# A change to a kernel

A Trainium2 kernel in raw Bass. Each change is traced through the code before it is run; then its result is given, and at the end why.

## The inputs

From the reference program:

~~~python
D_MODEL = 1024
BATCH = 1
SEQ = 512
DEPTH = 2
A_HEADS = 8
HEAD_DIM = 64
A_WIDTH = A_HEADS * HEAD_DIM
IDX_HEADS = 4
IDX_DIM = 64
TOPK_MAX = 256
Q_BLOCK = 128
ATTN_SCALE = HEAD_DIM ** -0.5
IDX_SCALE = (IDX_DIM ** -0.5) * (IDX_HEADS ** -0.5)
ROPE_THETA = 500000.0
ROT_DIM = HEAD_DIM // 4
B_HEADS = 4
B_DK = 32
B_DV = 64
B_KWIDTH = B_HEADS * B_DK
B_VWIDTH = B_HEADS * B_DV
GATE_RANK = 16
GATE_TAU = 16.0
CHUNK = 64
POOL_WINDOWS = (2, 4, 8, 16)
C_GROUPS = 4
C_GROUP_DIM = 64
C_WIDTH = C_GROUPS * C_GROUP_DIM
MIX_WIDTH = A_WIDTH + B_VWIDTH + C_WIDTH
SPLIT_SIZES = (
    A_WIDTH, A_WIDTH, A_WIDTH,
    IDX_HEADS * IDX_DIM, IDX_DIM, IDX_HEADS,
    B_KWIDTH, B_KWIDTH, B_VWIDTH, B_VWIDTH,
    GATE_RANK,
    C_WIDTH,
)
IN_WIDTH = sum(SPLIT_SIZES)
D_FF = 2816
CONV_WIDTH = 3
EPS = 1e-6
DEPTH_2 = 4
GRID_W = 64
CTX_LEN = 256
N_MIXERS = 3
MIX_WIDTH_2 = D_MODEL
A_HEADS_2 = 16
A_KV_HEADS = 4
A_GROUP = A_HEADS_2 // A_KV_HEADS
WIN_H = 8
WIN_W = 16
def setup_inputs(seed=0):
    out = dict(first_inputs(seed))
    for name, value in second_inputs(seed + 1).items():
        if name != "x":
            out[name + "_2"] = value
    return out
def setup_inputs(seed=0):
    import zlib
    import numpy as np
    out = dict(_drawn_inputs(seed))
    spreads = {}
    factors = {'b_gate': 8.0,
     'gla_norm_g': 5.83,
     'conv_b': 6.623,
     'final_norm_g': 2.865,
     'norm_g_2': 8.0,
     'ada_b_2': 7.922,
     'a_q_g_2': 8.0,
     'a_k_g_2': 8.0,
     'b_q_g_2': 8.0,
     'b_k_g_2': 8.0,
     'b_rpb_2': 8.0,
     'c_q_g_2': 8.0,
     'c_k_g_2': 8.0,
     'c_lam_q1_2': 64.0,
     'c_lam_k1_2': 64.0,
     'c_lam_q2_2': 7.657,
     'c_lam_k2_2': 8.0,
     'c_subln_g_2': 8.0}
    for name, (base, spread) in spreads.items():
        noise = np.random.default_rng([zlib.crc32(name.encode()), seed]).standard_normal(out[name].shape)
        drawn = base * np.exp(spread * noise) if base else spread * noise
        out[name] = __import__('jax').numpy.asarray(drawn.astype(out[name].dtype))
    for name, factor in factors.items():
        out[name] = (out[name] * factor).astype(out[name].dtype)
    return out
~~~

## The kernel

This version passes the check below. Parts that the changes do not touch are left out, as marked.

~~~python
from contextlib import ExitStack, contextmanager
import numpy as np
import concourse.bass as bass
from concourse import mybir
ALU = mybir.AluOpType
ACT = mybir.ActivationFunctionType
AX_X = mybir.AxisListType.X
F32 = mybir.dt.float32
F32R = mybir.dt.float32r
I32 = mybir.dt.int32
ds = bass.ds
P = 128
D = 1024
KD = D // P
S = 512
CTX = 256
N = S + CTX
# ... lines 18 to 23 left out
A_W, IDX_H = 512, 4
PAIRS1 = A_W // P
KEEP = 128
B_H, B_DK, B_DV = 4, 32, 64
SUB = 32
NSUB = S // SUB
# ... lines 30 to 32 left out
T_Q, T_K, T_QI, T_KI, T_QB, T_KB, T_RB, T_GL, T_U, T_ALL = 0, 4, 8, 10, 11, 12, 13, 15, 16, 18
V_B, V_WI, V_ALL = 512, 768, 772
LEAD_TILES = (T_KI, T_QI, T_QI + 1)
LATER_TILES = (*range(T_Q, T_Q + 4), *range(T_K, T_K + 4), T_GL, T_QB, T_KB, T_RB, T_RB + 1, T_U, T_U + 1)
# ... lines 37 to 40 left out
SLOT, RING = KD * P, 4
# ... lines 42 to 50 left out
C_ID, C_ONE, C_ALL = 0, P, 2 * P
# ... lines 52 to 76 left out
    at = nc.next_id()
    sems = [nc.alloc_semaphore(name=f"{name}_{at}", num=num) for name, num in zip(names, turns.next(), strict=False)]
# ... lines 79 to 82 left out
def sbuf(nc, mem, name, shape, dtype=F32):
    return mem.enter_context(nc.sbuf_tensor(f"{name}_{nc.next_id()}", shape, dtype))
class Chain:
    def __init__(self, engine, sem):
        self.engine, self.sem, self.n = engine, sem, 0
# ... lines 88 to 111 left out
def split_low(nc, pool, M, WS, pos, count, high, split, after=lambda j: None):
# ... lines 113 to 124 left out
        last = pe.matmul(out, a(i), b(j), start=start and n == 0, stop=stop and n == 2)
# ... lines 126 to 131 left out
class SquareSum:
# ... lines 133 to 135 left out
        self.nc, self.M, self.n, self.sq, self.added = nc, M, n, sq, added
# ... lines 137 to 145 left out
    def add(self, dve, k):
        dve.wait_ge(self.squared, k + 1)
        total, square = self.added[:, :self.n], self.sq[:, k % 2, :self.n]
# ... lines 149 to 169 left out
    def sum_parts_and_spread(self, pe):
        summed, rooted, inverted = self.ends
# ... lines 172 to 181 left out
    def lay_roots(self, dve):
        summed, rooted, inverted = self.ends
# ... lines 184 to 189 left out
    def sum_and_spread(self, pe):
        summed, rooted, inverted = self.ends
# ... lines 192 to 198 left out
    def root(self, act):
        summed, rooted, inverted = self.ends
        act.wait_ge(summed, 1)
        column_root(self.nc, self.M, self.n).then_inc(rooted, 1)
    def invert(self, dve):
        summed, rooted, inverted = self.ends
        dve.wait_ge(rooted, 1)
        self.nc.vector.reciprocal(self.M.rstd[:, 0:self.n // P], self.M.rstd[:, 0:self.n // P]).then_inc(inverted, 1)
class PassageSum(SquareSum):
# ... lines 208 to 218 left out
        v, M, pars = self.nc.vector, self.M, self.pars
# ... lines 220 to 270 left out
    def sum_and_spread(self, pe):
        M = self.M
        summed, rooted, inverted = self.ends
        pe.wait_ge(self.squares_added, KD - 1)
        for squares, pair in ((self.added, M.pairs[:, 0:2]), (self.weighted, M.pairs[:, 1:3])):
# ... lines 276 to 288 left out
    def root(self, act):
        M, s = self.M, self.nc.scalar
        summed, rooted, inverted = self.ends
# ... lines 292 to 296 left out
    def invert(self, dve):
        summed, rooted, inverted = self.ends
        dve.wait_ge(rooted, 1)
        self.nc.vector.reciprocal(self.M.rstd[:, 0:QT], self.M.rstd[:, 0:QT]).then_inc(inverted, 1)
        dve.wait_ge(rooted, 2)
        self.nc.vector.reciprocal(self.M.x_rstd[:], self.M.x_rstd[:])
def column_sums(pe, M, squares, bank, start, stop):
    for m in range(squares.shape[1] // P):
        last = pe.matmul(M.ps[:, bank + m, 0:1], squares[:, m * P:(m + 1) * P], M.const[:, C_ONE:C_ONE + 1],
                         start=start, stop=stop)
# ... lines 307 to 318 left out
class Residual:
    SEMS = "const2_loaded", "ones_loaded"
    def __init__(self, nc, M, const2, const2_dram, ones_at):
        self.nc, self.M, self.const2, self.dram, self.ones_at = nc, M, const2, const2_dram, ones_at
# ... lines 323 to 332 left out
    def spread(self, pe, scaled):
# ... lines 334 to 336 left out
    def scale(self):
        M = self.M
        for k in range(KD):
            self.nc.vector.scalar_tensor_tensor(M.xT[:, k, 0:S], M.xT[:, k, 0:S], M.fg[:, k:k + 1], root_columns(M, S),
                                                ALU.mult, ALU.mult)
class NormedInput:
    SEMS = "scaled", "input_high", "low_even", "low_odd", "part_high", "part_low"
    def __init__(self, nc, M, n, gains, shifts, h, sems, by_parts=False):
        self.nc, self.M, self.n, self.gains, self.shifts, self.h = nc, M, n, gains, shifts, h
# ... lines 346 to 349 left out
    def scale(self, dve, k):
        if k >= 4 + self.ahead:
            dve.wait_ge(self.low[k % 2], (k - 4) // 2 + 1 - self.ahead * (k % 2 == 0))
        elif k == 4:
            dve.wait_ge(self.part_low, 2)
        for (a, b), gain in zip(segments(self.n), self.gains):
            self.nc.vector.scalar_tensor_tensor(self.h[:, k % 4, a:b], self.M.xT[:, k, a:b], gain[:, k:k + 1],
                                                self.root[:, a:b], ALU.mult, ALU.mult).then_inc(self.scaled, 1)
# ... lines 358 to 411 left out
def start(nc, M, stream, x, const, const1, final_g, cond, positions, params):
# ... lines 413 to 417 left out
    with ExitStack() as mem:
# ... lines 419 to 421 left out
        with stage(nc, M.turns, "head_split", "pos_loaded", "rate_loaded", "cond_loaded", "identity_loaded", "rest_loaded",
# ... lines 423 to 426 left out
            ones_set, reduced, squared, eps_set, paired, summed, rooted, inverted = sems[7:15]
# ... lines 428 to 443 left out
            def _(pe):
                def sums(k):
                    for m in range(QT):
                        last = pe.matmul(M.ps[:, m, 0:1], squares[:, k, m * P:(m + 1) * P], M.ones[:, 0:1],
                                         start=k == 0, stop=k == KD - 2)
                    return last
# ... lines 450 to 469 left out
            def _(dve):
                def add_pair(k):
                    dve.wait_ge(squared, k + 2)
                    nc.vector.tensor_tensor(squares[:, k, :], squares[:, k, :], squares[:, k + 1, :], ALU.add
                                            ).then_inc(paired, 1)
# ... lines 475 to 491 left out
                nc.vector.reciprocal(M.rstd[:, 0:QT], M.rstd[:, 0:QT]).then_inc(inverted, 1)
            @block.scalar
            def _(act):
# ... lines 495 to 501 left out
                act.wait_ge(summed, 1)
# ... lines 503 to 510 left out
def in_projection(nc, M, stream, first, pos, h):
    scale = (64 ** -0.5) * (IDX_H ** -0.5)
# ... lines 513 to 515 left out
    with ExitStack() as mem:
# ... lines 517 to 525 left out
        with stage(nc, M.turns, *LOADED, "high", "split", "multiplied", "evicted", "gates_copied", "act_copied", "cos_part",
# ... lines 527 to 636 left out
            def _(act):
# ... lines 638 to 651 left out
                for j in range(S_IN):
# ... lines 653 to 665 left out
                    if tiles_at <= j < values_at:
                        n = j - tiles_at
                        gate = T_RB <= LATER_TILES[n] < T_RB + 2
                        nc.scalar.activation(M.prj[:, LATER_TILES[n], :], M.ps[:, n % 3, :],
                                             ACT.Silu if gate else ACT.Copy,
                                             scale=B_DK ** -0.5 if LATER_TILES[n] == T_QB else 1.0
# ... lines 672 to 674 left out
                    if j == values_at - 1:
# ... lines 676 to 678 left out
                        nc.scalar.activation(soft[:], soft[:], ACT.Exp, scale=-1.0).then_inc(log_step, 1)
                        act.wait_ge(log_step, 2)
                        nc.scalar.activation(soft[:], soft[:], ACT.Ln, bias=1.0).then_inc(log_done, 1)
                    if j == S_IN - 3:
                        act.wait_ge(decay_step, 2)
                        nc.scalar.activation(M.eb[:], decay[:], ACT.Exp, scale=1 / TAU).then_inc(eb_done, 1)
                        act.wait_ge(decay_step, 3)
                        nc.scalar.activation(kd[:], soft[:], ACT.Exp, scale=1 / TAU).then_inc(eb_done, 1)
# ... lines 687 to 778 left out
def linear_stage(nc, M, stream, first, pos, n, consume, scratch=None, source=None, KC=KD,
                 out=None, next_par=None):
# ... lines 781 to 876 left out
class Modulation:
    SEMS = (*LOADED, "row_done", "row_copied", "columns_done")
    def __init__(self, nc, M, row, index, stream, first, pos, sems, banks, columns):
        self.nc, self.M, self.index, self.stream, self.first, self.pos = nc, M, index, stream, first, pos
        self.loaded, (self.row_done, self.row_copied, self.columns_done) = sems[:RING], sems[RING:]
        self.banks, self.columns = banks, columns
        self.row = row
# ... lines 884 to 886 left out
    def products(self, pe, slots):
        for j in slots:
# ... lines 889 to 895 left out
            for i in range(2):
                strip = P // 4 * (2 * (j % 2) + i)
# ... lines 898 to 905 left out
    def turn(self, pe, groups=range(3 * KD // 4)):
# ... lines 907 to 935 left out
R, BLOCKS = 8, SUB // 8
class FarFactors:
    SEMS = "far_cleared", "far_diff", "far_exped", "far_done"
    def __init__(self, nc, M, mem):
        self.nc, self.M = nc, M
# ... lines 941 to 957 left out
    def exponentials(self, act):
        for a in range(BLOCKS):
            act.wait_ge(self.far_diff, a + 1)
            x = self.keys[:, a - 1, :, 0:a * R] if a else self.queries[:]
            self.nc.scalar.activation(x, x, ACT.Exp, scale=1 / TAU).then_inc(self.far_exped, 1)
# ... lines 963 to 973 left out
class MixedIn:
# ... lines 975 to 977 left out
    def __init__(self, nc, M, mem, index, stream, first, pos, far):
        self.nc, self.M, self.far = nc, M, far
        self.modulation_at = index, stream, first, pos
        sb = lambda name, shape: sbuf(nc, mem, name, shape)
        self.row = sb("row", [P, 3 * D])
# ... lines 983 to 1028 left out
class RowOperands:
    def __init__(self, nc, M, mem, n_queries, n_keys, q_tile, q_scale, k_tile, band=None):
        self.nc, self.n_keys, self.scale, self.band = nc, n_keys, q_scale, band
# ... lines 1032 to 1048 left out
        return self.nc.scalar.activation(self.q_part(s, 0, cols), self.queries(t, cols), ACT.Copy, scale=self.scale)
# ... lines 1050 to 1074 left out
    def scores(self, pe, out, s, s_keys, q0, keys):
        half = lambda hd: slice(64 * hd, 64 * hd + 64)
# ... lines 1077 to 1082 left out
class FirstRows:
# ... lines 1084 to 1086 left out
    def use(self, sems):
        (self.queries_high, self.queries_low, self.keys_high, self.keys_low, self.band_loaded,
         self.windowed, self.fronts_copied, self.cleared) = sems
    def highs(self, act):
        self.o.q_high(0, 0, self.q_cols).then_inc(self.queries_high, 1)
        self.o.k_high(0, 0, self.k_cols).then_inc(self.keys_high, 1)
    def lows(self, pool):
        pool.wait_ge(self.queries_high, 1)
        self.o.q_low_plain(0, 0, self.q_cols).then_inc(self.queries_low, 1)
        pool.wait_ge(self.keys_high, 1)
        self.o.k_low(0, 0, self.k_cols).then_inc(self.keys_low, 1)
    def query_low(self, dve):
        dve.wait_ge(self.queries_high, 1)
        self.o.q_low(0, 0, self.q_cols).then_inc(self.queries_low, 1)
# ... lines 1101 to 1104 left out
    def key_low(self, pool):
        pool.wait_ge(self.keys_high, 1)
        self.o.k_low(0, 0, self.k_cols).then_inc(self.keys_low, 1)
        pool.wait_ge(self.keys_low, 1)
    def copy_fronts(self, pool):
        pool.wait_ge(self.queries_low, 1)
        self.o.q_front(0).then_inc(self.fronts_copied, 1)
        pool.wait_ge(self.fronts_copied, 1)
    def add_windows(self, pool):
        self.o.clear_context().then_inc(self.cleared, 1)
        pool.wait_ge(self.band_loaded, 32)
        for hd in range(2):
            self.o.add_window(0, hd).then_inc(self.windowed, 1)
class Works:
    def __init__(self, groups, shared_keys=None):
        self.groups = groups
# ... lines 1121 to 1158 left out
def difference_attention(nc, M, W, operands, v_col, out, gate, minus):
    X, works, groups = W.X, W.works, W.groups
# ... lines 1161 to 1164 left out
    with ExitStack() as mem:
        prob, probT = sbuf(nc, mem, "prob", [P, 2 * ring, n_keys]), sbuf(nc, mem, "probT", [P, 2, n_keys // P, P])
        clamped, scaled = sbuf(nc, mem, "clamped", [P, 2, N]), sbuf(nc, mem, "scaled", [P, N])
        low, total, inv = (sbuf(nc, mem, name, [P, 2 * X]) for name in ("low", "total", "inv"))
# ... lines 1169 to 1174 left out
        summed = M.ps[:, 7, 0:P]
        half = lambda cols, i: (cols[1] * i // 2, cols[1] * (i + 1) // 2)
# ... lines 1177 to 1182 left out
        with stage(nc, M.turns, "scored", "maxed", "exped", "inverted", "weight_known", "combined", "turned",
                   "front_copied", "back_copied", "weighted", "raw_copied", "clamp_done", "squared", "reduced",
                   "queries_high", "queries_low", "keys_high", "keys_low") as (block, sems):
            (scored, maxed, exped, inverted, weight_known, combined, turned, front_copied, back_copied, weighted,
             raw_copied, clamp_done, squared, reduced, queries_high, queries_low, keys_high, keys_low) = sems
            @block.gpsimd
            def _(pool):
                for y in range(X + 3):
                    if y < X:
                        g, n = works[y][0] + 1, y - W.start[works[y][0]]
                        if g < len(groups):
                            p, q_cols, k_cols, _ = groups[g]
                            if n < 2:
                                pool.wait_ge(queries_high, g)
                                pool.wait_ge(combined, y + 1)
                                operands.q_low_plain(g % 2, p, half(q_cols, n)).then_inc(queries_low, 1)
                            elif n < 4:
                                pool.wait_ge(keys_high, g)
                                pool.wait_ge(combined, y + 1)
                                operands.k_low(g % 2, p, half(k_cols, n - 2)).then_inc(keys_low, 1)
# ... lines 1203 to 1210 left out
            def _(pe):
# ... lines 1212 to 1220 left out
                for x in range(X + 3):
                    if x < X:
                        g, p, m, keys, _ = works[x]
                        if g and W.opens(x):
                            pe.wait_ge(queries_low, 2 * g)
                            pe.wait_ge(keys_low, 2 * g)
# ... lines 1227 to 1249 left out
            def _(act):
                for x in range(X + 6):
# ... lines 1252 to 1258 left out
                    if x < X:
                        for hd in range(2):
# ... lines 1261 to 1264 left out
                            nc.scalar.activation(unit(x, hd), scores(x, hd), ACT.Exp, bias=low[:, u:u + 1],
                                                 accum_out=total[:, u:u + 1]).then_inc(exped, 1)
                    if 3 <= x < X + 3:
# ... lines 1268 to 1271 left out
                        nc.scalar.activation(M.prj[:, p, m * P // 2:m * P // 2 + P], summed, ACT.Copy,
                                             scale=inv[:, 2 * y:2 * y + 1]).then_inc(raw_copied, 1)
                    if x < X and works[x][0] + 1 < len(groups):
# ... lines 1275 to 1278 left out
                        if n == 1:
                            operands.k_high(g % 2, p, k_cols).then_inc(keys_high, 1)
                    if x - 4 in ends:
# ... lines 1282 to 1287 left out
                        nc.scalar.activation(far_part, raw(g), ACT.Square, scale=2.0 ** -70).then_inc(squared, 1)
            @block.vector
            def _(dve):
# ... lines 1291 to 1294 left out
                for x in range(X + 8):
# ... lines 1296 to 1298 left out
                    if 1 <= x <= X:
                        y = x - 1
                        dve.wait_ge(exped, 2 * y + 2)
                        nc.vector.reciprocal(inv[:, 2 * y:2 * y + 2], total[:, 2 * y:2 * y + 2]).then_inc(inverted, 1)
# ... lines 1303 to 1329 left out
        with stage(nc, M.turns, "vector_step", "mean_done", "rooted", "factor_done", "act_scaled", "dve_scaled", "out_turned",
# ... lines 1331 to 1333 left out
            half = per_pair // 2
# ... lines 1335 to 1388 left out
def attention_by_keys(nc, M, W, operands, v_col, out, gate=None, bias=None, side=None):
    X, works, groups = W.X, W.works, W.groups
# ... lines 1391 to 1398 left out
    with ExitStack() as mem:
        prob, probT = sbuf(nc, mem, "prob", [P, 4, n_keys]), sbuf(nc, mem, "probT", [P, 4, n_keys // P, P])
        low, total, inv = (sbuf(nc, mem, name, [P, 2 * X]) for name in ("low", "total", "inv"))
        turn_at = lambda x, hd, j: (M.ps[:, 4 + 2 * hd, j * P:j * P + P] if j < 4 else
                                    M.ps[:, 5, (hd * W.tail(x) + j - 4) * P:(hd * W.tail(x) + j - 3) * P])
        with stage(nc, M.turns, "scored", "maxed", "exped", "inverted", "turned", "turn_copied",
                   "dve_turn_copied", "weighted", "gate_applied", "gated", "queries_high", "queries_low", "keys_high",
                   "keys_low", "band0_loaded", "band1_loaded", "windowed", "fronts_copied", *(side.SEMS if side else ())) as (block, sems):
# ... lines 1407 to 1425 left out
            def _(pool):
                for g in range(1, len(groups)):
# ... lines 1428 to 1433 left out
                    if pool_queries:
                        pool.wait_ge(queries_high, g)
                        operands.q_low_plain(g % 2, p, q_cols).then_inc(queries_low, 1)
                        if g < banded:
                            pool.wait_ge(queries_low, g)
                            operands.q_front(g % 2).then_inc(fronts_copied, 1)
                    if W.loads[g]:
                        pool.wait_ge(keys_high, W.key_loads(g))
                        operands.k_low(W.key_slot[g], p, k_cols).then_inc(keys_low, 1)
# ... lines 1443 to 1445 left out
            def _(pe):
                for x in range(X + 2):
                    if x < X:
                        g, p, m, keys, _ = works[x]
                        if g and W.opens(x):
                            pe.wait_ge(queries_low, g)
                            if g < banded:
                                pe.wait_ge(fronts_copied, g)
                            if W.loads[g]:
                                pe.wait_ge(keys_low, W.key_loads(g))
# ... lines 1456 to 1498 left out
            def _(act):
                def exponential(x, hd):
# ... lines 1501 to 1504 left out
                    nc.scalar.activation(prob[:, u % 4, c0:c0 + n], W.scores(M, x, hd)[:, c0:c0 + n], ACT.Exp,
                                         bias=low[:, u:u + 1], scale=-1.0 if works[x][4] else 1.0,
                                         accum_out=total[:, u:u + 1]).then_inc(exped, 1)
# ... lines 1508 to 1514 left out
                for x in range(X + 1):
# ... lines 1516 to 1527 left out
                    if x < X and works[x][0] + 1 < len(groups):
# ... lines 1529 to 1535 left out
                        if n == min(1 if operands.band else 2, last - 1) and W.loads[g + 1]:
                            operands.k_high(W.key_slot[g + 1], p, k_cols).then_inc(keys_high, 1)
            @block.vector
            def _(dve):
                def invert(y):
                    dve.wait_ge(exped, 2 * y + 2)
                    nc.vector.reciprocal(inv[:, 2 * y:2 * y + 2], total[:, 2 * y:2 * y + 2]).then_inc(inverted, 1)
                for x in range(X + 3):
                    if 1 <= x < X and not W.double(x):
                        invert(x - 1)
                    if x >= 3:
                        p, m = works[x - 3][1:3]
                        dve.wait_ge(weighted, x - 2)
                        for c, t, n in pieces(m):
                            dst, summed = out[:, p, t:t + n], M.ps[:, 7, c:c + n]
                            if gate is None:
                                ins = nc.vector.tensor_copy(dst, summed)
                            else:
                                ins = nc.vector.tensor_tensor(dst, summed, M.prj[:, gate[0] + p, t:t + n], ALU.mult)
# ... lines 1555 to 1576 left out
                    if 1 <= x <= X and (x == X or W.double(x)):
                        invert(x - 1)
# ... lines 1579 to 1591 left out
                    if x < X and works[x][0] + 1 < len(groups) and not pool_queries and x - W.start[works[x][0]] == 2:
                        g = works[x][0] + 1
                        dve.wait_ge(queries_high, g)
                        operands.q_low(g % 2, groups[g][0], groups[g][1]).then_inc(queries_low, 1)
# ... lines 1596 to 1599 left out
        self.groups = groups
# ... lines 1601 to 1605 left out
        return [(t, i) for t in range(4) for i in range(2)] if n == NT else [(0, 0), (2, 0)]
    def units_at(self, g, j):
        if g + 1 == len(self.groups):
            return []
        units, n = self.units(g + 1), len(self.groups[g][4])
        at = range(1, n - 1) if n == NT else range(n)
        return [u for i, u in enumerate(units) if at[i * len(at) // len(units)] == j]
    def key_slot(self, g):
        return self.groups[g][0] // 4
def attention_by_columns(nc, M, C, operands, v_col, out, gate_tile):
    groups, steps = C.groups, C.steps
    G, T = len(groups), len(steps)
    half = lambda hd: slice(64 * hd, 64 * hd + 64)
    shape = lambda g: (groups[g][1], groups[g][2][1] - groups[g][2][0])
    place = lambda ap, g: ap.rearrange("p (t n) -> p t n", n=shape(g)[1])
    rows_of = lambda t, g: t[:, groups[g][0]:groups[g][0] + groups[g][1], slice(*groups[g][2])]
    q_at = lambda g, i: operands.qq[g % 2][:, i, 0:S]
# ... lines 1623 to 1640 stand in the diff
                        nc.gpsimd.tensor_tensor(place(q_at(g + 1, 1), g + 1), rows_of(M.prj, g + 1),
                                                place(q_at(g + 1, 0), g + 1), ALU.subtract).then_inc(queries_low, 1)
                    if s % 2:
                        pool.wait_ge(exped, 2 * (s + 1))
                        if s >= 5:
                            pool.wait_ge(summed, s // 2 - 1)
                        nc.gpsimd.tensor_tensor(pair[:, s // 2 % 2], prob[:, (s - 1) % 3], prob[:, s % 3], ALU.add
                                                ).then_inc(paired, 1)
                    if s == 1:
                        pool.wait_ge(keys_high, 1)
                        operands.k_low(1, groups[second][0], (0, N)).then_inc(keys_low, 1)
            @block.tensor
            def _(pe):
                def rank(g, unit, bank):
                    t, i = unit
                    if len(groups[g][4]) == NT:
                        pieces = [(0, t, 3 * P * i, 3 * P)]
                    else:
                        pieces = [(2 * P * x, t + x, S, 2 * P) for x in range(2)]
                    for c, q, k, n in pieces:
                        for hd in range(2):
                            last = pe.matmul(M.ps[:, bank + hd, c:c + n], q_at(g, 0)[half(hd), q * P:(q + 1) * P],
                                             operands.kk[C.key_slot(g)][half(hd), 0, k:k + n], start=True, stop=True)
                    last.then_inc(ranked, 1)
                def turn(g):
                    if len(groups[g][4]) == NT:
                        pe.wait_ge(lowered, g + 1)
                    else:
                        pe.wait_ge(maxed, C.units_before[g + 1])
                    pe.transpose(M.ps[:, 0, 0:P], low[:, g % 2, :], M.const[:, C_ID:C_ID + P]).then_inc(turned, 1)
                def score(s):
                    g, j = steps[s]
                    kb, kk = groups[g][4][j], operands.kk[C.key_slot(g)]
                    if j == 0 and g:
                        pe.wait_ge(queries_low, g)
                        if g == second:
                            pe.wait_ge(keys_low, 1)
# ... lines 1678 to 1680 left out
                    for n, (a, b) in enumerate(((0, 0), (1, 0), (0, 1))):
                        for hd in range(2):
                            pe.matmul(at(hd), kk[half(hd), a, kb * P:(kb + 1) * P], q_at(g, b)[half(hd), :],
                                      start=n == 0, stop=False)
                    if j == 0:
                        pe.wait_ge(shifted, g + 1)
                    for hd in range(2):
                        last = pe.matmul(at(hd), ones[half(hd), :], shift[half(hd), g % 2, :], start=False, stop=True)
                    last.then_inc(scored, 1)
                def weigh(s):
                    g, j = steps[s]
                    p, blocks = groups[g][0], groups[g][4]
                    kb, first, final = blocks[j], j == 0, j == len(blocks) - 1
                    pe.wait_ge(exped, 2 * (s + 1))
                    if first and g:
                        pe.wait_ge(gated, g)
                    for hd in range(2):
                        last = pe.matmul(M.ps[half(hd), 6, :], M.vtok[:, kb, v_col(p) + 64 * hd:v_col(p) + 64 * hd + 64],
                                  prob[:, s % 3, hd, :], start=first, stop=final)
                    last.then_inc(taken, 1)
                def total(q):
# ... lines 1702 to 1712 stand in the diff
                    rank(0, unit, 2 * (n % 3))
                    keep_running(pe, M, 1, 7)
# ... lines 1715 to 1720 stand in the diff
                    units = C.units_at(g, j)
                    for unit in units:
                        at = C.units_before[g + 1] + C.units(g + 1).index(unit)
                        if unit == C.units(g + 1)[0]:
                            pe.wait_ge(queries_high, g + 1)
                            pe.wait_ge(shifted, g + 1)
                            if g + 1 == second:
                                pe.wait_ge(keys_high, 1)
                        pe.wait_ge(maxed, at)
# ... lines 1730 to 1748 stand in the diff
                for s, (g, j) in enumerate(steps):
                    if j == 0 and g + 1 < G:
                        if g:
                            act.wait_ge(scored, s)
                        nc.scalar.copy(place(q_at(g + 1, 0), g + 1), rows_of(M.prj, g + 1)).then_inc(queries_high, 1)
                        if g == 0:
                            operands.k_high(1, groups[second][0], (0, N)).then_inc(keys_high, 1)
                    act.wait_ge(scored, s + 1)
                    if s >= 3:
                        act.wait_ge(taken, s - 2)
                        act.wait_ge(paired, (s - 3) // 2 + 1)
                    for hd in range(2):
                        nc.scalar.activation(prob[:, s % 3, hd, :], M.ps[:, 2 + 2 * (s % 2) + hd, :], ACT.Exp
                                             ).then_inc(exped, 1)
            @block.vector
            def _(dve):
                v = nc.vector
                def largest(g, unit, bank):
                    t, i = unit
                    n = C.units_before[g] + C.units(g).index(unit)
                    dve.wait_ge(ranked, n + 1)
                    if len(groups[g][4]) == NT:
                        dst, src = parts[:, g % 2, :, t, i], M.ps[:, bank:bank + 2, 0:3 * P]
                    else:
                        dst = low[:, g % 2, :].rearrange("p (h x) -> p h x", h=2)[:, :, t:t + 2]
                        src = M.ps[:, bank:bank + 2, :].rearrange("p h (x n) -> p h x n", n=2 * P)
                    v.tensor_reduce(dst, src, AX_X, ALU.max, negate=True).then_inc(maxed, 1)
                    if len(groups[g][4]) == NT and unit == C.units(g)[-1]:
                        dve.wait_ge(maxed, n + 1)
                        v.tensor_reduce(low[:, g % 2, :].rearrange("p (h x) -> p h x", h=2)[:, :, 0:4],
                                        parts[:, g % 2], AX_X, ALU.min).then_inc(lowered, 1)
                def lay_shift(g):
                    dve.wait_ge(turned, g + 1)
                    v.tensor_tensor(shift[:, g % 2, :].rearrange("p (t n) -> p t n", n=P),
                                    M.ps[:, 0, 0:P].unsqueeze(1).broadcast_to([P, 4, P]),
                                    pick[:].unsqueeze(2).broadcast_to([P, 4, P]), ALU.mult).then_inc(shifted, 1)
                def gate(g):
                    z = rows_of(out, g)
# ... lines 1787 to 1801 stand in the diff
                for n, unit in enumerate(C.units(0)):
                    largest(0, unit, 2 * (n % 3))
                dve.wait_ge(pick_made, 1)
                lay_shift(0)
                for s, (g, j) in enumerate(steps):
# ... lines 1807 to 1819 stand in the diff
    gates = M.prj[:, T_RB:T_RB + 2, :]
    half = lambda h: slice(64 * (h % 2), 64 * (h % 2) + 64)
    strip = lambda h: slice(B_DK * h, B_DK * (h + 1))
    wedges = ((0, R // 2, R // 2), (R // 2, R, R))
    with ExitStack() as mem:
        sb = lambda name, shape: sbuf(nc, mem, name, shape)
        pair = sb("pair", [P, BLOCKS, R, NSUB, R])
        sums, after, fade = sb("sums", [P, S]), sb("after", [P, B_DV, NSUB]), sb("fade", [P, B_DV, NSUB])
        gained = sb("gained", [P, B_DV, NSUB])
        att = sb("att", [P, QT, B_H, P])
        row = sb("row", [P, 3 * D])
        sq, heads, rstd = sb("sq_o", [P, 2, S]), sb("heads", [P, 2, S]), sb("rstd_o", [P, 2, QT, 2])
        with stage(nc, M.turns, "added", "gained_copied", "faded", "scanned", "cleared", "diff", "clamped", "exped", "times_k", "times_q",
                   "summed", "sums_copied", "att_summed", "att_copied", "out_done", "act_copied", "dve_copied", "squared",
                   "square_sum", "rooted", "inverted", "spread", "gated", "head_split",
                   *Modulation.SEMS) as (block_program, sems):
            (added, gained_copied, faded, scanned, cleared, diff, clamped, exped, times_k, times_q, summed, sums_copied,
             att_summed, att_copied, out_done, act_copied, dve_copied, squared, square_sum, rooted, inverted, spread,
             gated, head_split) = sems[:24]
            modulation = Modulation(nc, M, row, index, stream, first, pos, sems[24:], (6, 7), M.ps[:, 5, 0:6 * KD])
# ... lines 1840 to 1843 left out
            def _(pe):
                slots = lambda a, b: modulation.products(pe, range(a, b))
                columns = lambda a, b: modulation.turn(pe, range(a, b))
                def near_summed(a):
                    pe.wait_ge(times_q, 2 * (a + 1))
                    for i in range(R):
                        x = F_SUM + SUB - 1 - (a * R + i)
                        last = pe.matmul(subs(M.ps[:, 4, :])[:, :, a * R:(a + 1) * R], const1[:, x:x + P],
                                         pair[:, a, i], start=i == 0, stop=i == R - 1)
                    last.then_inc(summed, 1)
                def turned_with_far(m):
                    for h in range(B_H):
                        pe.matmul(M.ps[:, h, m * P:(m + 1) * P], sums[:, m * P:(m + 1) * P],
                                  ident[:, strip(h)].unsqueeze(1).broadcast_to([P, 4, SUB]), start=True, stop=False,
                                  skip_group_check=True)
                    for a in range(1, BLOCKS):
                        for h in range(B_H):
                            last = pe.matmul(subs(M.ps[:, h, m * P:(m + 1) * P])[:, :, a * R:(a + 1) * R],
                                             far.keys[strip(h), a - 1, 4 * m:4 * m + 4, :].rearrange(
                                                 "p c j -> p (c j)"),
                                             far.queries[strip(h), 4 * m:4 * m + 4, a - 1, :], start=False,
                                             stop=a == BLOCKS - 1, skip_group_check=True)
                    return last
                def weighted(m):
                    for h in range(B_H):
                        last = pe.matmul(M.ps[half(h), h, m * P:(m + 1) * P],
                                         M.vtok[:, m, V_B + B_DV * h:V_B + B_DV * (h + 1)], att[:, m, h, :],
                                         start=True, stop=False, skip_group_check=True)
                    for c in range(max(1, 4 * m), 4 * m + 4):
                        for h in range(B_H):
                            last = pe.matmul(M.ps[half(h), h, c * SUB:(c + 1) * SUB], after[strip(h), :, c - 1],
                                             far.q_state[strip(h), c * SUB:(c + 1) * SUB], start=False,
                                             stop=c % 4 == 3, skip_group_check=True)
                    return last
                for c in range(NSUB):
                    tokens = slice(SUB * (c % 4), SUB * (c % 4) + SUB)
# ... lines 1880 to 1924 left out
                for i in range(2):
# ... lines 1926 to 1929 left out
                    last.then_inc(spread, 1)
                columns(5, 6)
            @block_program.gpsimd
            def _(pool):
                g = nc.gpsimd
                g.memset(pair[:, :, 0:R // 2, :, R // 2:R], 0.0).then_inc(cleared, 1)
# ... lines 1936 to 1941 left out
            def _(act):
                rows = lambda g: modulation.copy_rows(act, range(g, g + 1))
                def near(a):
# ... lines 1945 to 1948 left out
                    for w, (i0, i1, n) in enumerate(wedges):
                        act.wait_ge(clamped, 2 * a + w + 1)
                        x = pair[:, a, i0:i1, :, 0:n]
                        nc.scalar.activation(x, x, ACT.Exp, scale=-1 / TAU).then_inc(exped, 1)
# ... lines 1953 to 1962 left out
                act.wait_ge(summed, BLOCKS)
                nc.scalar.copy(sums[:], M.ps[:, 4, :]).then_inc(sums_copied, 1)
# ... lines 1965 to 1968 left out
                for h in (1, 3):
                    nc.scalar.copy(heads[half(h), h // 2, :], M.ps[half(h), h, :]).then_inc(act_copied, 1)
# ... lines 1971 to 1976 left out
                nc.scalar.activation(rstd[:].rearrange("p i m x -> p (i m x)"), M.ps[:, 4, 0:4 * QT], ACT.Sqrt,
                                     bias=M.eps[:, 0:1], scale=1.0 / B_DV).then_inc(rooted, 1)
# ... lines 1979 to 1982 left out
            def _(dve):
# ... lines 1984 to 1993 left out
                for a in range(BLOCKS):
# ... lines 1995 to 1998 left out
                    if a == 0:
                        dve.wait_ge(cleared, 1)
# ... lines 2001 to 2014 left out
                for h in (0, 2):
                    v.tensor_copy(heads[half(h), h // 2, :], M.ps[half(h), h, :]).then_inc(dve_copied, 1)
# ... lines 2017 to 2024 left out
                for i in range(2):
                    dve.wait_ge(gated, i + 1)
                    dve.wait_ge(spread, i + 1)
                    v.tensor_tensor(M.hT[:, 4 + i, 0:S], gates[:, i, :], M.ps[:, i, :], ALU.mult)
                modulation.store(dve)
def feed_forward(nc, M, stream, first, pos, gains, glu, consume, next_par, passage=None):
    par = M.par
    with ExitStack() as mem:
# ... lines 2033 to 2037 left out
        with stage(nc, M.turns, *LOADED, "high", "split", "multiplied", "a_copied", "tap", "silu_done", "b_taken",
                   "cleared", "glu_high", "glu_split", "tile_taken", "par_loaded", *NormedInput.SEMS,
                   *PassageSum.SEMS) as (block, sems):
            loaded = sems[:RING]
            high, split, multiplied, a_copied, tap, silu_done, b_taken, cleared, glu_high, glu_split = sems[RING:RING + 10]
# ... lines 2043 to 2100 left out
            def _(act):
# ... lines 2102 to 2105 left out
                act.wait_ge(cleared, 1)
# ... lines 2107 to 2138 left out
            def _(dve):
# ... lines 2140 to 2142 left out
                nc.vector.memset(a[:, :, 0:2], 0.0).then_inc(cleared, 1)
                dve.wait_ge(cleared, 1)
# ... lines 2145 to 2238 left out
def values_projection(nc, M, stream, first, pos, gains, shifts, h, residual=None):
    cols = min(512, M.v_width)
    per, groups = SLOT // cols, M.v_width // cols
# ... lines 2242 to 2303 left out
def tiles_projection(nc, M, stream, first, pos, widths, q_tiles, z_tile, rope, const2, modulate_next, rows_ahead=None,
                     map_weight=None, residual=None):
    tiles = len(widths)
# ... lines 2307 to 2315 left out
    with ExitStack() as mem, stage(
# ... lines 2317 to 2323 left out
        loaded, sems = sems[:RING], sems[RING:]
        high, split, multiplied, evicted, squared, summed, rooted, inverted, spread, normed, gate_copied = sems[:11]
# ... lines 2326 to 2332 left out
        bank = lambda t: 2 * (t % 2)
# ... lines 2334 to 2369 left out
        def _(pe):
            def sum_rows(b):
# ... lines 2372 to 2379 left out
                last.then_inc(summed, 1)
            def spread_rows(i):
# ... lines 2382 to 2391 left out
                last.then_inc(spread, 1)
# ... lines 2393 to 2414 left out
        def _(act):
            for t in range(tiles):
# ... lines 2417 to 2423 left out
                if j == 2:
                    act.wait_ge(summed, len(batches))
                    for (a, b), used in zip(segments(N), (P, P if widths[0] == N else 2 * (z_tile - q_tiles) * 16)):
                        nc.scalar.activation(rows[0:used, a:b], M.ps[0:used, 4 + a // 512, 0:b - a], ACT.Sqrt,
                                             bias=M.eps[0:used, 0:1], scale=1.0 / HEAD).then_inc(rooted, 1)
                act.wait_ge(multiplied, KD * (t + 1))
                if t < z_tile:
                    nc.scalar.activation(M.prj[:, t, 0:n], flat(bank(t), n), ACT.Copy, scale=gain(t)
                                         ).then_inc(evicted, 1)
                    if t >= 6:
                        act.wait_ge(summed, (t - 6) // 4 + 1)
# ... lines 2435 to 2438 left out
                if j == 7:
                    act.wait_ge(spread, len(pairs))
# ... lines 2441 to 2447 left out
        def _(dve):
# ... lines 2449 to 2461 left out
            for a, b in segments(N):
                used = P if a == 0 or widths[0] == N else 2 * (z_tile - q_tiles) * 16
                nc.vector.reciprocal(rows[0:used, a:b], rows[0:used, a:b]).then_inc(inverted, 1)
# ... lines 2465 to 2471 left out
            for i, pair in enumerate(pairs):
                dve.wait_ge(spread, i + 1)
# ... lines 2474 to 2479 left out
        self.nc, self.M, self.lams, self.lambda_init, self.par = nc, M, lams, lambda_init, par
# ... lines 2481 to 2491 left out
        v, M = self.nc.vector, self.M
# ... lines 2493 to 2523 left out
def second_block(nc, M, stream, first, pars, const2_dram, bias_dram, lams, out):
    at = first
    latent = lambda m: (2 * m, ((0, 0, S), (S, S, CTX)), None)
    context = lambda m: (2 * m, ((S, 0, CTX),), None)
    with ExitStack() as two:
        sb = lambda name, shape: sbuf(nc, two, name, shape)
        const2 = M.const2 = sb("const2", [P, X_WIN])
        M.spreads = sbuf(nc, two, "spreads", [P, 4, P], F32R)
# ... lines 2532 to 2606 left out
def program(nc, x, positions, stream, params, const, const1, final_g, cond, ctx, params2, const2, bias_band,
            lams, out):
    with ExitStack() as mem:
        sb = lambda *spec: sbuf(nc, mem, *spec)
        M = Memory()
        M.turns = Turns(nc)
        x_all = sb("xT", [P, KD + 1, N])
        M.xT, M.x2 = x_all[:, 1:KD + 1, :], x_all[:, 0:KD, :]
        M.W = sb("W", [P, RING, SLOT])
        M.head = sb("head", [P, 2, SLOT], F32R)
        M.const = sb("const", [P, C_ALL])
        small = sb("small", [P, 2 * WHOLE])
        M.eps, M.fg, M.rstd = small[:, 0:1], small[:, 1:1 + KD], small[:, 1 + KD:1 + KD + NT]
        M.minus, M.sub_gain = small[:, 16:17], small[:, 17:18]
        M.gain, M.shift = (small[:, i:i + 2 * KD].rearrange("p (x k) -> p x k", k=KD) for i in (32, 48))
        M.fg_square, M.last_pair, M.x_rstd, M.eps_square = small[:, 64:72], small[:, 72:74], small[:, 74:78], small[:, 78:79]
        M.pairs = small[:, 80:83]
        M.mods = sb("mods", [P, LAYERS, 3 * KD, 2])
        pars = sb("par2", [P, LAYERS, R_ALL])
        M.ps = mem.enter_context(nc.psum_tensor("ps", [P, 8, 512], F32))
# ... lines 2627 to 2633 left out
        M.xT = M.x2
# ... lines 2635 to 2638 left out
def constants():
# ... lines 2640 to 2648 left out
    inv = np.float32(500000.0) ** (-np.arange(0, 16, 2, dtype=np.float32) / np.float32(16))
# ... lines 2650 to 2700 left out
def paired(w, axis):
# ... lines 2702 to 2736 left out
    row = np.arange(NEAR)[None, :] % ROWS - np.arange(P)[:, None] % ROWS + ROWS - 1
# ... lines 2738 to 2758 left out
def kernel(**inputs):
# ... lines 2760 to 2762 left out
    const, const1, const2 = constants()
# ... lines 2764 to 2793 left out
~~~

## The check

Each version is built for the chip and then run in the instruction-level simulator with its race detector on. The run must end, and the outputs must be finite and agree with the reference within bounds. A version can fail by a data race, a semaphore race, a deadlock, NaN or inf, wrong values, a read of memory that it has not written, or a refusal by the build. The simulator fills memory that was never written with NaN and refuses most reads of bytes that still belong to an earlier tile.

## Change 1, to the kernel above

~~~diff
--- before.py
+++ after.py
@@ -1623,18 +1623,23 @@
     second = [g for g in range(G) if C.key_slot(g)][0]
     with ExitStack() as mem:
         sb = lambda name, shape, *dtype: sbuf(nc, mem, name, shape, *dtype)
-        prob, inv = sb("prob", [P, 3, 2, S]), sb("inv", [P, S])
+        prob, inv, sides = sb("prob", [P, 3, 2, S]), sb("inv", [P, P]), sb("sides", [P, 2, 32])
         parts, low = sb("parts", [P, 2, 2, 4, 2]), sb("low", [P, 2, P])
         pair = sb("pair", [P, 2, 2, S])
         shift, ones, pick = sb("shift", [P, 2, S], F32R), sb("ones", [P, P], F32R), sb("pick", [P, 4])
         with stage(nc, M.turns, "ranked", "maxed", "lowered", "turned", "shifted", "scored", "exped", "taken", "gated",
                    "inverted", "scaled", "queries_high", "queries_low", "keys_high", "keys_low", "cleared", "ones_made",
-                   "pick_made", "paired", "summed") as (block, sems):
+                   "pick_made", "paired", "summed", "sides_cleared", "sides_made", "spread") as (block, sems):
             (ranked, maxed, lowered, turned, shifted, scored, exped, taken, gated, inverted, scaled, queries_high,
-             queries_low, keys_high, keys_low, cleared, ones_made, pick_made, paired, summed) = sems
+             queries_low, keys_high, keys_low, cleared, ones_made, pick_made, paired, summed,
+             sides_cleared, sides_made, spread) = sems
             @block.gpsimd
             def _(pool):
                 nc.gpsimd.memset(low[:], 0.0).then_inc(cleared, 1)
+                nc.gpsimd.memset(sides[:], 0.0).then_inc(sides_cleared, 1)
+                pool.wait_ge(sides_cleared, 1)
+                for hd in range(2):
+                    nc.gpsimd.memset(sides[:, hd, 16 * hd:16 * hd + 16], 1.0).then_inc(sides_made, 1)
                 for s, (g, j) in enumerate(steps):
                     if j == 0 and g + 1 < G:
                         pool.wait_ge(queries_high, g + 1)
@@ -1702,11 +1707,27 @@
                     g, j = steps[2 * q]
                     pe.wait_ge(paired, q + 1)
                     if j == 0 and g:
-                        pe.wait_ge(inverted, g)
+                        pe.wait_ge(scaled, g)
                     for hd in range(2):
-                        last = pe.matmul(M.ps[half(hd), 7, :], M.const[:, C_ONE:C_ONE + 64], pair[:, q % 2, hd, :],
-                                         start=j == 0, stop=j == len(groups[g][4]) - 2)
+                        for t in range(4):
+                            last = pe.matmul(M.ps[32 * t:32 * t + 32, 7, 0:P], sides[:, hd, :],
+                                             pair[:, q % 2, hd, t * P:(t + 1) * P], start=j == 0 and hd == 0,
+                                             stop=j == len(groups[g][4]) - 2 and hd == 1)
                     last.then_inc(summed, 1)
+                def spread_inverse(g):
+                    pe.wait_ge(inverted, g + 1)
+                    for t in range(4):
+                        for hd in range(2):
+                            c = C_ID + 32 * t + 16 * hd
+                            last = pe.matmul(M.ps[half(hd), 7, t * P:(t + 1) * P],
+                                             M.const[:, c:c + 1].broadcast_to([P, 64]), inv[:],
+                                             start=True, stop=True)
+                    last.then_inc(spread, 1)
+                def sums(s):
+                    if s >= 3 and s % 2:
+                        total(s // 2 - 1)
+                    if s - 2 in C.start[1:]:
+                        spread_inverse(C.start.index(s - 2) - 1)
                 for n, unit in enumerate(C.units(0)):
                     if n >= 3:
                         pe.wait_ge(maxed, n - 2)
@@ -1715,6 +1736,7 @@
                 turn(0)
                 keep_running(pe, M, 2, 7)
                 pe.wait_ge(ones_made, 1)
+                pe.wait_ge(sides_made, 2)
                 for s, (g, j) in enumerate(steps):
                     score(s)
                     n = len(groups[g][4])
@@ -1730,19 +1752,20 @@
                         rank(g + 1, unit, 0)
                         if unit == units[0] and s:
                             weigh(s - 1)
-                            if s >= 3 and s % 2:
-                                total(s // 2 - 1)
+                            sums(s)
                     if not units:
                         if j == n - 1 and n == NT and g + 1 < G:
                             turn(g + 1)
                         if s:
                             weigh(s - 1)
-                            if s >= 3 and s % 2:
-                                total(s // 2 - 1)
+                            sums(s)
                     if j == n - 1 and n < NT and g + 1 < G:
                         turn(g + 1)
                 weigh(T - 1)
+                if T - 2 in C.start[1:]:
+                    spread_inverse(G - 2)
                 total(T // 2 - 1)
+                spread_inverse(G - 1)
             @block.scalar
             def _(act):
                 nc.scalar.copy(ones[:], M.const[:, C_ONE:C_ONE + P]).then_inc(ones_made, 1)
@@ -1787,15 +1810,14 @@
                     dve.wait_ge(taken, C.start[g + 1])
                     v.tensor_tensor(z, place(M.ps[:, 6, :], g), rows_of(M.prj[:, gate_tile:, :], g), ALU.mult
                                     ).then_inc(gated, 1)
-                def divide(g):
+                def invert(g):
+                    dve.wait_ge(summed, C.start[g + 1] // 2)
+                    v.reciprocal(inv[:], M.ps[:, 7, 0:P]).then_inc(inverted, 1)
+                def scale(g):
                     z = rows_of(out, g)
-                    dve.wait_ge(summed, C.start[g + 1] // 2)
-                    if g:
-                        dve.wait_ge(scaled, g)
-                    v.reciprocal(inv[:], M.ps[:, 7, :]).then_inc(inverted, 1)
+                    dve.wait_ge(spread, g + 1)
                     dve.wait_ge(gated, g + 1)
-                    dve.wait_ge(inverted, g + 1)
-                    v.tensor_tensor(z, z, place(inv[:], g), ALU.mult).then_inc(scaled, 1)
+                    v.tensor_tensor(z, z, place(M.ps[:, 7, :], g), ALU.mult).then_inc(scaled, 1)
                 v.tensor_tensor(pick[:], M.const[:, C_ID:C_ID + 4], M.const[:, C_ID + 64:C_ID + 68], ALU.add
                                 ).then_inc(pick_made, 1)
                 dve.wait_ge(cleared, 1)
@@ -1807,13 +1829,18 @@
                     if j == 0 and g:
                         gate(g - 1)
                     if j == 1 and g:
-                        divide(g - 1)
+                        invert(g - 1)
+                    if s - 2 in C.start[1:]:
+                        scale(C.start.index(s - 2) - 1)
                     for unit in C.units_at(g, j):
                         largest(g + 1, unit, 0)
                     if j == len(groups[g][4]) - 1 and g + 1 < G:
                         lay_shift(g + 1)
                 gate(G - 1)
-                divide(G - 1)
+                if T - 2 in C.start[1:]:
+                    scale(G - 2)
+                invert(G - 1)
+                scale(G - 1)
 def gated_linear_attention(nc, M, far, index, stream, first, pos):
     par, const1, ident = M.par, M.const1, M.const[:, C_ID:C_ID + P]
     q, k, decay, eb, kd_tok = M.prj[:, T_QB, :], M.prj[:, T_KB, :], M.decay, M.eb, M.kd_tok
~~~

### Trace

1. The diff, hunk by hunk.
 - Buffers: `inv` shrinks from [P, S] to [P, P], and `sides` [P, 2, 32] is new. Semaphores `sides_cleared`, `sides_made` and `spread` are new.
 - GpSimd: one memset of zero on `sides`, a wait, and two memsets of 1.0.
 - PE: `total` writes bank 7, columns 0:128, in four 32-partition strips. `spread_inverse` and `sums` are new. The wait in `total` moves from `inverted` to `scaled`. A wait on `sides_made` is added.
 - PE loop and tail: `sums(s)` replaces two calls, and the tail gains spreads.
 - DVE: `divide` splits into `invert` and `scale`, which are placed at different steps.

2. What does `total` compute? `sides[:, 0, 0:16]` and `sides[:, 1, 16:32]` are 1.0 and the rest is 0. For strip t, rows 32t..32t+15 receive the head 0 column sums of tokens t*128..t*128+127. Rows 32t+16..32t+31 receive those of head 1. All 128 rows of columns 0:128 are written and positive wherever the old sums were. `spread_inverse` takes identity column c = 32t + 16hd, so it picks row c of `inv` and lays it on `half(hd)`, columns t*128 onward. The largest c is 112, inside the identity. The token order is restored to that of bank 6, so `place(M.ps[:, 7, :], g)` matches `gate`. The zero weights meet only finite entries of `inv`, since no row is left unwritten.

3. Are the written bits right? With `hd` outermost, the four starts at j == 0 go to quadrants 0, 1, 2 and 3, one each. The Trainium skill's page "PSUM — Partial Sum Buffer" says that a start clears the bank only on the quadrants that the output touches. Strip 1's start therefore does not clear strip 0's bits, and the hd == 1 products add. For j > 0 nothing starts. The stop falls only on hd == 1 of the last pair, where j = len - 2. In `spread_inverse` each matmul starts and overwrites its own columns. A later start in the same half clears bits but not data, and nothing accumulates afterwards. The next `total` starts afresh, so the bits left by the spread and by `keep_running` do not matter.

4. Are the operands legal? `sides[:, hd, :]` is 128 by 32 fp32, and the moving side is 128 by 128 fp32. Outputs start at partitions 0, 32, 64 and 96, the column tiles that the tensor page lists. The spread's stationary operand has step 0 and 64 columns. It is fp32, so fast weight load is not involved, and the Trainium skill does not forbid step 0. `reciprocal` reads PSUM and writes fp32 SBUF. `scale` has one PSUM tensor input. GpSimd touches SBUF only. Space falls by 1536 - 256 bytes.

5. Do the first and middle trips line up? Pair q covers steps 2q and 2q+1, and `total(s // 2 - 1)` runs at odd s. Take a first group of 6 steps, so start[1] = 6. PE at s = 7 issues total(2), which raises `summed` to 3. DVE at s = 7 (j == 1) runs invert(0), waiting for 6 // 2 = 3. PE at s = 8 runs spread_inverse(0), since 8 - 2 = 6, with `inverted` ≥ 1. DVE at s = 8 runs scale(0), waiting for `spread` ≥ 1 and `gated` ≥ 1. PE at s = 9 runs total(3), with j = 0 and g = 1, waiting for `scaled` ≥ 1. Every bank 7 writer is thus behind the reader before it.

6. Can a group of two steps upset the order? Let start[g] = a and start[g+1] = a+2. DVE at a+1 does invert(g-1). At a+2 it does gate(g) and then scale(g-1). Gate(g) needs `taken` = a+2, given by weigh(a+1), which PE issues at a+2 just before `sums(a+2)`. The spread then follows and scale(g-1) is released. At a+3 PE runs total(a/2), waiting for `scaled` ≥ g, and DVE runs invert(g). No cycle appears.

7. Do ranks interleave badly? At such a step PE issues the first unit's rank, then weigh and sums, then the second unit's rank, which waits for `maxed` of the first. DVE does scale before `largest` of the first unit. The scale needs only the spread, which is issued before that second wait. At j == 1, invert needs the total, likewise issued after the first rank and before the second wait. `turn` in a two-step group comes after sums, and `lay_shift` comes after invert on DVE. In a six-step group the turn sits at j = 5, long after both. The order closes.

8. Does GpSimd or ScalarE hang on the later total? At s = a+3 the pool waits for `summed` ≥ a/2, reached by the total at PE step a+1, before the new `scaled` wait. At a+5 it needs a/2 + 1, the total at a+3, whose scale depends on steps up to a+2 only. ScalarE at s needs `paired` of (s-3)//2 + 1, which is older still. No loop forms.

9. The tail. If the last group has two steps, T - 2 = start[G-1] and the loop never reaches s = T. PE then runs weigh(T-1), spread(G-2), total and spread(G-1). DVE runs gate(G-1), scale(G-2), invert(G-1) and scale(G-1). The total waits for `scaled` ≥ G-1, given by scale(G-2). With a longer last group the condition is false, because the loop already served it at start + 2. Each g gets exactly one spread and one scale, in order.

10. The removed waits. DVE no longer waits for `inverted`, but DVE no longer reads `inv`. PE waits for it before reading. Could invert(g) overwrite `inv` while spread(g-1) reads it? scale(g-1) waits `spread` ≥ g and stands before invert(g) on DVE, so it cannot. `z` is still read after `gated` ≥ g+1. The columns 128:512 that spread(g) rewrites were read by scale(g-1), and the j == 0 total waited for that.

11. New names. PE waits for `sides_made` ≥ 2 before the step loop. The 1.0 memsets wait for `sides_cleared`, write disjoint columns, and both increment before PE passes. Only one engine increments each new semaphore. The stage now names 23 semaphores, while another stage printed names 24 plus the seven of `Modulation`. The allocator's lines are left out, so its per-turn count is not seen.

12. Weighing. No data, order or bit fault was found. The riskiest access is the spread's overwrite of bank 7 columns 0:128, from which the reciprocal has just read. `pe.wait_ge(inverted, g + 1)` closes it, and `pe.wait_ge(scaled, g)` closes the next one. What remains is a builder rule about the step-0 stationary operand or the strips, which no line shows. The forecast is that this version passes.

Verdict before the run: it passes the check (chance of passing: 88 in 100).

### Result

The version passed the check. It also gave the right result on a Trainium2 chip.

## Why change 1 passed

A near version failed with a data race:

~~~text
PsumBankConflict: PSUM bank conflict (core 0): PE WRITE(ps) and the earlier PE WRITE(ps) both use PSUM bank 7, partitions 0-31, and nothing orders them: the earlier instruction is PE instruction #7591 and engine PE is only synchronized with PE instructions through #7578. PSUM collision: two Tensor Engine matmuls from different row tiles (stationary operands at SBUF partitions 0 and 32, tiling mode 32x64) write the same PSUM bank quadrant (partitions 0-63 and 0-63) without ordering. The PE array runs different row tiles of one tiling mode concurrently; on trn2 this is NRT error 1004 (PSUM_COLLISION) at 4 or more fp32 columns per matmul and silently wrong sums at 1-2 columns.
[cut]
~~~

From that version to this one:

~~~diff
--- before.py
+++ after.py
@@ -1718,9 +1718,8 @@
                     pe.wait_ge(inverted, g + 1)
                     for t in range(4):
-                        strip = slice(32 * t, 32 * t + 32)
                         for hd in range(2):
                             c = C_ID + 32 * t + 16 * hd
                             last = pe.matmul(M.ps[half(hd), 7, t * P:(t + 1) * P],
-                                             M.const[strip, c:c + 1].broadcast_to([32, 64]), inv[strip, :],
+                                             M.const[:, c:c + 1].broadcast_to([P, 64]), inv[:],
                                              start=True, stop=True)
                     last.then_inc(spread, 1)
~~~

The fragile place is `spread_inverse`. Its eight matmuls all write bank 7 and nothing waits between them. For one `hd` the four values of `t` write the same partitions `half(hd)` at different columns.

The near version sliced both operands with `strip`, 32 partitions from 32t, so each `t` used another row tile. The message reports stationary operands at SBUF partitions 0 and 32, mode 32x64, both writing partitions 0-63. That fits t=0 and t=1 at `hd` 0 (likely; it names no loop values). Disjoint columns do not help. The rule is in the message and in the Trainium skill's PSUM page: different row tiles may not write one bank × quadrant at once.

Here `M.const[:, c:c + 1].broadcast_to([P, 64])` and `inv[:]` contract over all 128 partitions, so every matmul uses all the rows and no second row tile exists. The identity column c still picks row c. The 127 other rows are multiplied by zero, which needs them finite: `total` fills all 128 rows through `sides`, 32 per strip, with positive sums. `total` itself contracts over 128 rows, and its strips are column tiles in separate quadrants.

The trace in hindsight. Steps 2 and 4 came nearest: step 2 shows that full-height `inv` gives the right row and holds only finite values, and step 4 checks the output start partitions as column tiles. Neither asks which row tile the spread's stationary operand takes, the point on which the near version failed. Step 12 names the overwrite of columns 0:128 as the riskiest access; the semaphores there do hold. Step 11's semaphore allotment rests on left-out lines; the pass settles that doubt and, for simulator and chip, the step-0 stationary operand of step 4.

To carry over. When matmuls of one tiling mode with nothing ordering them write one PSUM bank and quadrant, check that their stationary operands do not start at different row tiles; disjoint output columns are not enough.
